# A change to a kernel

A Trainium2 kernel in raw Bass. Each change is traced through the code before it is run; then its result is given, and at the end why.

## The inputs

From the reference program:

~~~python
D_MODEL = 1024
BATCH = 1
SEQ = 512
DEPTH = 1
DEC_BATCH = 1
DEC_SEQ = 32
PAST_LEN = 1024
CHUNK = 64
LEFT_CHUNKS = 8
ATT_WINDOW = LEFT_CHUNKS * CHUNK
A_HEADS = 8
A_HEAD_DIM = 64
A_WIDTH = A_HEADS * A_HEAD_DIM
REL_CLIP = 128
R_HEADS = 4
R_KEY_DIM = 128
R_VAL_DIM = 128
R_WIDTH = R_HEADS * R_VAL_DIM
ROPE_BASE = 10000.0
D_FF = 4 * D_MODEL
NORM_EPS = 1e-6
GN_EPS = 1e-6
IN_SPLITS = (A_WIDTH, A_WIDTH, A_WIDTH, R_HEADS * R_KEY_DIM, R_HEADS * R_KEY_DIM, R_WIDTH, R_WIDTH, D_MODEL, D_MODEL)
IN_COLS = sum(IN_SPLITS)
IN_OFFSETS = tuple(int(o) for o in np.cumsum(IN_SPLITS)[:-1])
kernel_name = 'chunkband_relbias_attn_retention_hybrid_step'
_drawn_inputs = setup_inputs
def setup_inputs(seed: int = 0) -> dict:
    key = jax.random.key(seed)
    ks = jax.random.split(key, 18)
    def nrm(k, shape, scale):
        return scale * jax.random.normal(k, shape, jnp.float32)
    cache_len = min(ATT_WINDOW, PAST_LEN)
    return {
        'x_prompt': nrm(ks[0], (BATCH, SEQ, D_MODEL), 1.0),
        'x_sample': nrm(ks[1], (DEC_BATCH, DEC_SEQ, D_MODEL), 1.0),
        'cache_attn_k': nrm(ks[2], (DEPTH, DEC_BATCH, cache_len, A_HEADS, A_HEAD_DIM), 1.0),
        'cache_attn_v': nrm(ks[3], (DEPTH, DEC_BATCH, cache_len, A_HEADS, A_HEAD_DIM), 1.0),
        'state_retention': nrm(ks[4], (DEPTH, DEC_BATCH, R_HEADS, R_KEY_DIM, R_VAL_DIM), 1.0),
        'norm_mix_pre': 1.0 + nrm(ks[5], (DEPTH, D_MODEL), 0.05),
        'w_in': nrm(ks[6], (DEPTH, D_MODEL, IN_COLS), D_MODEL ** -0.5),
        'rel_bias_table': nrm(ks[7], (DEPTH, A_HEADS, 2 * REL_CLIP + 1), 0.5),
        'w_attn_out': nrm(ks[8], (DEPTH, A_WIDTH, D_MODEL), A_WIDTH ** -0.5),
        'w_ret_out': nrm(ks[9], (DEPTH, R_WIDTH, D_MODEL), R_WIDTH ** -0.5),
        'w_o': nrm(ks[10], (DEPTH, D_MODEL, D_MODEL), D_MODEL ** -0.5),
        'norm_mix_post': 1.0 + nrm(ks[11], (DEPTH, D_MODEL), 0.05),
        'norm_ffn_pre': 1.0 + nrm(ks[12], (DEPTH, D_MODEL), 0.05),
        'w_ff_up': nrm(ks[13], (DEPTH, D_MODEL, D_FF), D_MODEL ** -0.5),
        'w_ff_down': nrm(ks[14], (DEPTH, D_FF, D_MODEL), D_FF ** -0.5),
        'norm_ffn_post': 1.0 + nrm(ks[15], (DEPTH, D_MODEL), 0.05),
    }
def setup_inputs(seed=0):
    import zlib
    import numpy as np
    out = dict(_drawn_inputs(seed))
    spreads = {}
    factors = {}
    for name, (base, spread) in spreads.items():
        noise = np.random.default_rng([zlib.crc32(name.encode()), seed]).standard_normal(out[name].shape)
        drawn = base * np.exp(spread * noise) if base else spread * noise
        out[name] = jnp.asarray(drawn.astype(out[name].dtype))
    for name, factor in factors.items():
        out[name] = (out[name] * factor).astype(out[name].dtype)
    return out
~~~

## The kernel

This version passes the check below. Parts that the changes do not touch are left out, as marked.

~~~python
from contextlib import ExitStack
import concourse.bass as bass
import numpy as np
from concourse import mybir
D = 1024
P = 128
KT = D // P
SEQ, DEC = 512, 32
T = SEQ + DEC
HALF = T // 2
TILES = [(0, P), (P, P), (2 * P, P), (3 * P, P), (SEQ, DEC)]
AH, AD = 8, 64
PAIRS = AH // 2
CACHE = 512
RH, RD = 4, 128
CLIP = 128
TABLE = 2 * CLIP + 1
PAST = 1024
EPS = 1e-6
IN_COLS = 5632
D_FF = 4 * D
STAGE = 2 * P
RC = 136
NEG = -1.0e30
Z_AQ, Z_AK, Z_AV, Z_GATE, Z_SPARE, Z_RQ, Z_RK, Z_RV, Z_RG, Z_SLOTS = 0, 4, 8, 4, 12, 20, 24, 28, 32, 36
# ... lines 26 to 35 left out
    rope = np.zeros((P, 2, T), f)
# ... lines 37 to 51 left out
class Order:
    def __init__(self, eng, sem):
        self.eng, self.sem, self.base, self.n = eng, sem, 0, 0
    def after(self, ins):
        ins.then_inc(self.sem, 1)
        self.n += 1
        self.eng.wait_ge(self.sem, self.base + self.n)
    def flatten(self):
        self.base, self.n = self.base + self.n, 0
    def body(self, i, per):
        self.start = self.base
        self.base, self.n, self.per = self.start + i * per, 0, per
    def leave(self, count):
        assert self.n == self.per, (self.n, self.per)
        self.base, self.n = self.start + count * self.per, 0
def build(nc, a, outs):
    fp, fr = mybir.dt.float32, mybir.dt.float32r
    ALU, ACT, AX = mybir.AluOpType, mybir.ActivationFunctionType, mybir.AxisListType
    ctx = ExitStack()
    with ctx:
        def sem(name):
            return ctx.enter_context(nc.semaphore(name))
        arena_bytes = 212 * 1000
        arena = ctx.enter_context(nc.sbuf_tensor("arena", [P, arena_bytes // 4], fp))
        first = nc.sbuf_base - arena_bytes
        top = [first]
        def place(name, shape, dtype=fp, at=None):
            size = 4 * int(np.prod(shape[1:]))
            size += -size % 32
            where = top[0] if at is None else at
            if at is None:
                top[0] += size
                assert top[0] <= first + arena_bytes, (name, top[0] - first - arena_bytes)
            ends[name] = where + size
            return nc.alloc_sbuf_tensor_at(name, shape, dtype, offset=where)
# ... lines 87 to 100 left out
        rope = place("rope_sb", [P, 2, T])
# ... lines 102 to 119 left out
        bias = place("bias", [P, AH, 2 * P], at=z_at + 4 * T * Z_SPARE)
        kcT = place("kcT", [P, PAIRS, CACHE], at=ends["bias"])
        assert ends["kcT"] <= z_at + 4 * T * Z_RQ
        v_cache = place("v_cache", [P, 4, P])
        q_pad = place("q_pad", [P, 2, T])
# ... lines 125 to 129 left out
        v_nat = place("v_nat", [P, 5, P])
        att_nat = place("att_nat", [P, 5, P])
        neg_max = place("neg_max", [P, 8])
        row_sum = place("row_sum", [P, 8])
        row_inv = place("row_inv", [P, 8])
        att_end = top[0]
        top[0] = work_at
        head_c = place("head_c", [P, RC])
        gate_sig = place("gate_sig", [P, T])
        rq = place("rq", [P, T])
        rk = place("rk", [P, T])
        rv = place("rv", [P, T])
        rope_a = place("rope_a", [P, T])
        rope_b = place("rope_b", [P, T])
        rk_nat = place("rk_nat", [P, 5, P])
        rv_nat = place("rv_nat", [P, 5, P])
        ret_a = place("ret_a", [P, 4 * P + DEC])
        states = place("states", [P, 4, RD])
        state_new = place("state_new", [P, RD])
        ret_o = place("ret_o", [P, 5, RD])
        ret_n = place("ret_n", [P, 5, RD])
        gn_stats = place("gn_stats", [P, 5, 6])
        gn_mv = place("gn_mv", [P, 5, 2])
        gn_std = place("gn_std", [P, 5])
        gn_rstd = place("gn_rstd", [P, 5])
        top[0] = work_at
# ... lines 156 to 162 left out
        acc = [ctx.enter_context(nc.psum_tensor(f"acc{i}", [P, 2, 512], fp)) for i in range(2)]
        wk = ctx.enter_context(nc.psum_tensor("wk", [P, 2048], fp))
        wk_halves = [wk[:, 1024 * i:1024 * i + 1024].rearrange("p (n c) -> p n c", n=2) for i in range(2)]
        table_ext = nc.dram_tensor("table_ext", (AH, 3 * P), fp, kind="Internal").ap()
        ident_in, const_in = sem("ident_in"), sem("const_in")
        x_in = [sem(f"x_in{t}") for t in range(5)]
        w_in_sem = [sem("w_loaded0"), sem("w_loaded1")]
        cache_k_in, table_in, table_filled, table_out, hankel_in = (
            sem("cache_k_in"), sem("table_in"), sem("table_filled"), sem("table_out"), sem("hankel_in"))
        x_tr, x_copied, xg_ready, x_hi, x_lo, x_sum_act, x_sum_dve, var_clear = (
            sem("x_tr"), sem("x_copied"), sem("xg_ready"), sem("x_hi"), sem("x_lo"), sem("x_sum_act"), sem("x_sum_dve"), sem("var_clear"))
        kc_tr, kc_ready, bias_mm, bias_ready = sem("kc_tr"), sem("kc_ready"), sem("bias_mm"), sem("bias_ready")
        sum_mm, var_ready, std_ready, tok_rstd_ready, spread_mm, rstd_ready = (
            sem("sum_mm"), sem("var_ready"), sem("std_ready"), sem("tok_rstd_ready"), sem("spread_mm"), sem("rstd_ready"))
        hi_ready, lo_ready, mm_done, acc_free = sem("hi_ready"), sem("lo_ready"), sem("mm_done"), sem("acc_free")
        dve_order, act_order, pool_order = sem("dve_order"), sem("act_order"), sem("pool_order")
        pair_ready, kv_tr, k_nat_ready, v_nat_ready = sem("pair_ready"), sem("kv_tr"), sem("k_nat_ready"), sem("v_nat_ready")
        scores_mm, max_ready, probs_ready = sem("scores_mm"), sem("max_ready"), sem("probs_ready")
        pT_mm, pT_a, pT_b, pT_c = sem("pT_mm"), sem("pT_a"), sem("pT_b"), sem("pT_c")
        pv_mm, att_nat_ready, att_tr, attT_ready = sem("pv_mm"), sem("att_nat_ready"), sem("att_tr"), sem("attT_ready")
        k_out, v_out, v_cache_in = sem("k_out"), sem("v_out"), sem("v_cache_in")
        ret_const_in, gate_sig_ready, swish_ready, rotated = sem("ret_const_in"), sem("gate_sig_ready"), sem("swish_ready"), sem("rotated")
        ret_ready, rkv_tr, rk_nat_ready, rv_nat_ready = sem("ret_ready"), sem("rkv_tr"), sem("rk_nat_ready"), sem("rv_nat_ready")
        ret_s_mm, ret_a_ready, ret_o_mm, gn_var, gn_root = (
            sem("ret_s_mm"), sem("ret_a_ready"), sem("ret_o_mm"), sem("gn_var"), sem("gn_root"))
        ret_n_ready, ret_tr, retT_ready, state_out = sem("ret_n_ready"), sem("ret_tr"), sem("retT_ready"), sem("state_out")
        in_hi, in_lo, gates_ready, merge_ready, mid_hi_r, mid_lo_r = (
            sem("in_hi"), sem("in_lo"), sem("gates_ready"), sem("merge_ready"), sem("mid_hi_ready"), sem("mid_lo_ready"))
        sq_ready, sq_added = sem("sq_ready"), sem("sq_added")
        scaled_ready, x1_ready, h2_hi, h2_lo = sem("scaled_ready"), sem("x1_ready"), sem("h2_hi"), sem("h2_lo")
        relu2_ready, f_hi, f_lo = sem("relu2_ready"), sem("f_hi"), sem("f_lo")
        outT_ready, out_tr, y_stored, y_zero = sem("outT_ready"), sem("out_tr"), sem("y_stored"), sem("y_zero")
        out_nat = [sem("out_nat_even"), sem("out_nat_odd")]
        block = ctx.enter_context(nc.Block())
        CREDITS = {k_out: 32, v_out: 32, state_out: 32, attT_ready: 1, retT_ready: 1, ret_o_mm: 1, swish_ready: 1, sq_added: 2, f_lo: 2, acc_free: 2}
        G_RET, G_GATE, G_MERGE, G_WO, G_FFN = 3, 7, 11, 13, 15
        def halves(ap):
            return ap.rearrange("p (n c) -> p n c", n=2)
        def evacuated(eng, g, j):
            eng.wait_ge(acc_free, 4 * g + j + 3)
        w_in_v = a["w_in"].rearrange("(k p) n -> p k n", p=P)
        w_ao_v = a["w_attn_out"].rearrange("(k p) n -> p k n", p=P)
        w_ro_v = a["w_ret_out"].rearrange("(k p) n -> p k n", p=P)
        w_o_v = a["w_o"].rearrange("(k p) n -> p k n", p=P)
        w_up_v = a["w_ff_up"].rearrange("(k p) n -> p k n", p=P)
        w_dn_v = a["w_ff_down"].rearrange("(k p) n -> p k n", p=P)
        S_COL = {3: 0, 2: 512, 0: 896, 1: 1024, 4: 1504}
        P_COL = {0: 0, 1: P, 2: 3 * P, 3: 6 * P, 4: 10 * P}
        WIDTH = {0: P, 1: 2 * P, 2: 3 * P, 3: 4 * P, 4: CACHE + DEC}
        NEAR = {0: (0, P), 1: (0, 2 * P), 2: (P, 2 * P), 3: (2 * P, 2 * P), 4: (3 * P, P + DEC)}
        PT_COL = {3: 0, 2: 512, 0: 896, 1: 1024, 4: 1280}
        ORDER = (3, 2, 0, 1, 4)
        def x_psum(t):
            n = TILES[t][1]
            if t in (0, 1):
                return acc[t][:].rearrange("p n (k c) -> p (n k) c", k=4)
            if t in (2, 3):
                return wk[:, 1024 * (t - 2):1024 * (t - 1)].rearrange("p (k c) -> p k c", k=KT)
            return acc[0][:, 0, 0:KT * n].rearrange("p (k c) -> p k c", k=KT)
        def out_psum(m):
            return wk[:, 1024 * (m % 2):1024 * (m % 2) + 5 * P]
        @block.sync
        def _(sp):
# ... lines 226 to 228 left out
            def load(buf, src_a, src_b, col):
                sp.dma_start(w_raw[:, buf, 0:4, :], src_a[:, :, bass.ds(col, STAGE)]).then_inc(w_in_sem[buf], 16)
                sp.dma_start(w_raw[:, buf, 4:8, :], src_b[:, :, bass.ds(col, STAGE)]).then_inc(w_in_sem[buf], 16)
            def load_body(g, src_a, src_b, col):
                for buf in range(2):
                    sp.wait_ge(lo_ready, 4 * g - 2 + 2 * buf)
                    load(buf, src_a, src_b, col + STAGE * buf)
            load(0, w_in_v[:, 0:4], w_in_v[:, 4:8], 0)
            sp.dma_start(k_cache[:], a["cache_attn_k"].rearrange("(t p) c -> p t c", p=P)).then_inc(cache_k_in, 16)
            load(1, w_in_v[:, 0:4], w_in_v[:, 4:8], STAGE)
            sp.dma_start(rope[:], a["rope"]).then_inc(ret_const_in, 16)
            sp.dma_start(decay[:], a["decay"]).then_inc(ret_const_in, 16)
            sp.dma_start(state_in[:], a["state_retention"].rearrange("h d e -> d h e")).then_inc(ret_const_in, 16)
            with sp.Fori(1, G_MERGE) as g:
                load_body(g, w_in_v[:, 0:4], w_in_v[:, 4:8], 512 * g)
# ... lines 244 to 260 left out
        def _(pool):
            order = Order(pool, pool_order)
            pool.dma_start(table_row[:, 0:TABLE], a["rel_bias_table"]).then_inc(table_in, 16)
            pool.wait_ge(table_in, 16)
            pool.tensor_copy(table_row[:, TABLE:3 * P],
                             table_row[:, TABLE - 1:TABLE].to_broadcast([AH, 3 * P - TABLE])).then_inc(table_filled, 1)
            pool.wait_ge(table_filled, 1)
            pool.dma_start(table_ext, table_row[:]).then_inc(table_out, 16)
            pool.wait_ge(table_out, 16)
            pool.dma_start(hankel[:], bass.AP(table_ext.tensor, 1, [[1, P], [3 * P, AH], [1, 2 * P]])).then_inc(hankel_in, 16)
            pool.wait_ge(ret_const_in, 48)
            pool.wait_ge(acc_free, 2 + 4 * G_GATE)
            pool.wait_ge(attT_ready, PAIRS + 1)
            pool.wait_ge(k_out, 32 * PAIRS + 32)
            pool.wait_ge(v_out, 32 * PAIRS + 32)
            def row(slot):
                return z[:, bass.ds(slot, 1), :].rearrange("p a c -> p (a c)")
            def rotary(out, slot):
                order.after(pool.tensor_tensor(rope_a[:], row(slot), rope[:, 0, :], ALU.mult))
                for to, frm in ((0, RD // 2), (RD // 2, 0)):
                    ins = pool.tensor_tensor(rope_b[to:to + RD // 2, :],
                                             z[frm:frm + RD // 2, bass.ds(slot, 1), :].rearrange("p a c -> p (a c)"),
                                             rope[frm:frm + RD // 2, 1, :], ALU.mult)
                    order.after(ins)
                return pool.tensor_tensor(out[:], rope_a[:], rope_b[:], ALU.add)
            with pool.Fori(0, RH) as i:
                order.body(i, 7)
                pool.wait_ge(ret_o_mm, i + 1)
                order.after(rotary(rq, Z_RQ + i))
                rotary(rk, Z_RK + i).then_inc(rotated, 1)
                pool.wait_ge(rotated, i + 1)
                pool.wait_ge(gate_sig_ready, i + 1)
                pool.tensor_tensor(row(Z_RG + i), row(Z_RG + i), gate_sig[:], ALU.mult).then_inc(swish_ready, 1)
            order.leave(RH)
            pool.wait_ge(state_out, 32 * RH + 32)
            def add_squares(norm):
                if norm > 1:
                    pool.wait_ge(sum_mm, norm - 1)
                order.after(pool.memset(sqsum[:], 0.0))
                for m in range(KT):
                    k = KT * (norm - 1) + m
                    pool.wait_ge(sq_ready, k + 1)
                    ins = pool.tensor_tensor(sqsum[:], sqsum[:], sq[:, m % 2, :], ALU.add)
                    ins.then_inc(sq_added, 1)
                    pool.wait_ge(sq_added, k + 3)
            pool.wait_ge(mid_lo_r, KT)
            pool.memset(y_ffn[:], 0.0).then_inc(y_zero, 1)
            add_squares(1)
            pool.wait_ge(sum_mm, 1)
            order.after(pool.memset(sqsum[:], 0.0))
            for m in range(KT):
                pool.wait_ge(scaled_ready, m + 1)
                pool.tensor_tensor(xT[:, m, :], xT[:, m, :], scaled[:, m % 2, :], ALU.add).then_inc(x1_ready, 1)
                pool.wait_ge(sq_ready, KT + m + 1)
                pool.tensor_tensor(sqsum[:], sqsum[:], sq[:, m % 2, :], ALU.add).then_inc(sq_added, 1)
                pool.wait_ge(sq_added, KT + m + 3)
            add_squares(3)
            for m in range(KT):
                pool.wait_ge(scaled_ready, KT + m + 1)
                pool.tensor_tensor(y_ffn[:, m, :], xT[:, m, :], scaled[:, m % 2, :], ALU.add).then_inc(outT_ready, 1)
        @block.scalar
        def _(act):
            order = Order(act, act_order)
            def split_hi(u, v, wait_load=None):
                if wait_load is not None:
                    act.wait_ge(w_in_sem[v // 2], wait_load)
                act.activation(w_hi[:, v % 2], w_raw[:, v // 2, :, P * (v % 2):P * (v % 2) + P], ACT.Copy).then_inc(hi_ready, 1)
            def split_ahead(g, j):
                act.wait_ge(mm_done, 4 * g + j + 1)
                v = (j + 2) % 4
                split_hi(4 * g + j + 2, v, {0: 32 * (g + 1), 2: 32 * (g + 2)}.get(j))
# ... lines 332 to 350 left out
            def root(norm):
                act.wait_ge(var_ready, norm + 1)
                act.activation(tok_rstd[:, 0:5], tok_var[:, 0:5], ACT.Sqrt).then_inc(std_ready, 1)
            root(0)
            act.wait_ge(kc_tr, 1)
            act.activation(kcT[:], wk[:].rearrange("p (a b) -> p a b", a=PAIRS), ACT.Copy).then_inc(kc_ready, 1)
            with act.Fori(0, G_RET) as g:
                for j in range(4):
                    split_ahead(g, j)
            def exps(i, e):
                for k, t in enumerate(ORDER):
                    n = TILES[t][1]
                    if k in (0, 1, 3):
                        act.wait_ge(max_ready, 6 * i + 3 * e + (1, 2, 2, 3, 3)[k])
                    act.activation(probs[0:n, P_COL[t]:P_COL[t] + WIDTH[t]], wk[0:n, S_COL[t]:S_COL[t] + WIDTH[t]],
                                   ACT.Exp, bias=neg_max[0:n, t:t + 1], accum_out=row_sum[0:n, t:t + 1]).then_inc(probs_ready, 1)
            def probsT_copy(i, e):
                act.wait_ge(pT_mm, 6 * i + 3 * e + 2)
                act.activation(probsT[:, 512:1024], wk[:, 512:1024], ACT.Copy).then_inc(pT_b, 1)
            def store_kv(i):
                for nat, ready, stored, name in ((k_nat, k_nat_ready, k_out, "new_k"), (v_nat, v_nat_ready, v_out, "new_v")):
                    act.wait_ge(ready, i + 1)
                    act.dma_start(outs[name + "_prompt"].rearrange("(t p) c -> p t c", p=P)[:, :, bass.ds(P * i, P)],
                                  nat[:, 0:4, :]).then_inc(stored, 16)
                    act.dma_start(outs[name + "_sample"][:, bass.ds(P * i, P)], nat[0:DEC, 4, :]).then_inc(stored, 16)
            with act.Fori(0, PAIRS) as i:
                g = i + G_RET
                act.wait_ge(attT_ready, i + 1)
                act.dma_start(v_cache[:], a["cache_attn_v"].rearrange("(t p) c -> p t c", p=P)[:, :, bass.ds(P * i, P)])\
                    .then_inc(v_cache_in, 16)
                split_ahead(g, 0)
                act.wait_ge(kv_tr, i + 1)
                act.wait_ge(v_out, 32 * i + 32)
                act.activation(v_nat[:, 0:4, :], wk[:, 1024:1536].rearrange("p (t c) -> p t c", t=4), ACT.Copy)
                act.activation(v_nat[0:DEC, 4, :], wk[0:DEC, 1536:1664], ACT.Copy).then_inc(v_nat_ready, 1)
                split_ahead(g, 1)
                store_kv(i)
                exps(i, 0)
                probsT_copy(i, 0)
                split_ahead(g, 2)
                exps(i, 1)
                probsT_copy(i, 1)
                split_ahead(g, 3)
            act.wait_ge(attT_ready, PAIRS + 1)
            act.wait_ge(k_out, 32 * PAIRS + 32)
            act.wait_ge(v_out, 32 * PAIRS + 32)
            with act.Fori(0, RH) as i:
                g = i + G_GATE
                act.wait_ge(swish_ready, i + 1)
                split_ahead(g, 0)
                act.activation(gate_sig[:], z[:, bass.ds(Z_RG + i, 1), :].rearrange("p a c -> p (a c)"), ACT.Sigmoid)\
                    .then_inc(gate_sig_ready, 1)
                act.wait_ge(rkv_tr, i + 1)
                act.activation(rv_nat[:, 0:4, :], wk[:, 1024:1536].rearrange("p (t c) -> p t c", t=4), ACT.Copy)
                act.activation(rv_nat[0:DEC, 4, :], wk[0:DEC, 1536:1664], ACT.Copy).then_inc(rv_nat_ready, 1)
                split_ahead(g, 1)
                act.wait_ge(ret_a_ready, i + 1)
                act.dma_start(outs["new_state_prompt"][bass.ds(i, 1)].rearrange("h d e -> (h d) e"), states[:, 3, :]).then_inc(state_out, 16)
                act.dma_start(outs["new_state_sample"][bass.ds(i, 1)].rearrange("h d e -> (h d) e"), state_new[:]).then_inc(state_out, 16)
                split_ahead(g, 2)
                act.wait_ge(gn_var, i + 1)
                act.activation(gn_std[:, 0:4], gn_std[:, 0:4], ACT.Sqrt)
                act.activation(gn_std[0:DEC, 4:5], gn_std[0:DEC, 4:5], ACT.Sqrt).then_inc(gn_root, 1)
                split_ahead(g, 3)
            act.wait_ge(mm_done, 4 * G_MERGE)
            for k in range(KT):
                if k == 4:
                    act.wait_ge(retT_ready, RH + 1)
                if k == 0:
                    act.wait_ge(attT_ready, PAIRS + 1)
                act.activation(act_hi[:, k, :], z[:, k if k < 4 else Z_RQ + k - 4, :], ACT.Copy).then_inc(in_hi, 1)
            act.wait_ge(acc_free, 2 + 4 * G_MERGE)
            with act.Fori(0, 2) as i:
                for j in range(4):
# ... lines 425 to 431 left out
            with act.Fori(0, 2) as i:
                for j in range(4):
                    split_ahead(i + G_WO, j)
                    evacuated(act, i + G_WO, j)
                    act.wait_ge(sq_added, 4 * i + j + 1)
                    act.activation(sq[:, j % 2, :], y_mix[:, 4 * i + j, :], ACT.Square).then_inc(sq_ready, 1)
            root(1)
            for m in range(KT):
                act.wait_ge(x1_ready, m + 1)
                act.activation(act_hi[:, m, :], xT[:, m, :], ACT.Copy, scale=gains[:, 2, m:m + 1]).then_inc(h2_hi, 1)
                act.wait_ge(sq_added, KT + m + 1)
                act.activation(sq[:, m % 2, :], xT[:, m, :], ACT.Square).then_inc(sq_ready, 1)
            root(2)
            def up(c, i):
                for j in range(4):
                    g = G_FFN + 4 * c + i
                    split_ahead(g, j)
                    k = 8 * c + 4 * i + j
                    evacuated(act, g, j)
                    act.wait_ge(f_lo, k + 1)
                    ins = act.activation(relu2[:, j % 2, :], relu[:, j % 2, :], ACT.Square)
                    ins.then_inc(relu2_ready, 1)
                    act.wait_ge(relu2_ready, k + 1)
                    act.activation(mid_hi[:, 4 * i + j, :], relu2[:, j % 2, :], ACT.Copy).then_inc(f_hi, 1)
# ... lines 456 to 463 left out
            for m in range(KT):
                if m < KT - 2:
                    split_ahead(G_FFN + 14 + m // 4, m % 4)
                evacuated(act, G_FFN + 14 + m // 4, m % 4)
                act.wait_ge(sq_added, 2 * KT + m + 1)
                act.activation(sq[:, m % 2, :], y_ffn[:, m, :], ACT.Square).then_inc(sq_ready, 1)
            root(3)
# ... lines 471 to 475 left out
        def _(pe):
            def column_tile(g, j, hi, lo, kt=range(KT), dst=None, first_=True, last=True, before=None):
                dst = acc[j % 2] if dst is None else dst
                if first_:
                    pe.wait_ge(lo_ready, 4 * g + j + 1)
                    pe.wait_ge(acc_free, 4 * g + j + 1)
                ks = list(kt)
                for k in ks:
                    if before:
                        before(k)
                    for n in range(2):
                        cols = slice(HALF * n, HALF * n + HALF)
                        pe.matmul(dst[:, n, 0:HALF], w_hi[:, j % 2, k, :], hi[:, k, cols], start=(k == ks[0]), stop=False)
                    for n in range(2):
                        cols = slice(HALF * n, HALF * n + HALF)
                        pe.matmul(dst[:, n, 0:HALF], w_hi[:, j % 2, k, :], lo[:, k, cols], start=False, stop=False)
                    for n in range(2):
                        cols = slice(HALF * n, HALF * n + HALF)
                        ins = pe.matmul(dst[:, n, 0:HALF], w_lo[:, j % 2, k, :], hi[:, k, cols], start=False, stop=(k == ks[-1]))
                if last:
                    ins.then_inc(mm_done, 1)
            def tr(out, in_):
                n = in_.shape[0]
                return pe.transpose(out, in_, ident[0:n, 0:n])
# ... lines 500 to 514 left out
            def feature_sum(norm):
                for t, (s, n) in enumerate(TILES):
                    ins = pe.matmul(wk[0:n, 1024 + t:1025 + t], sqsum[:, s:s + n], ones[:, 0:1], start=True, stop=True)
                ins.then_inc(sum_mm, 1)
            def spread(norm):
                pe.wait_ge(tok_rstd_ready, norm + 1)
                for t, (s, n) in enumerate(TILES):
                    ins = pe.matmul(wk[:, s:s + n], tok_rstd[0:n, t:t + 1].to_broadcast([n, P]), ident[0:n, 0:n], start=True, stop=True)
                ins.then_inc(spread_mm, 1)
# ... lines 524 to 538 left out
            def scores(i, e):
                for t in ORDER:
                    s, n = TILES[t]
                    q = q_pad[:, e, s:s + n]
                    if t < 4:
                        ins = pe.matmul(wk[:, S_COL[t]:S_COL[t] + WIDTH[t]], q, k_pair[:, 0:WIDTH[t]], start=True, stop=True)
                    else:
                        pe.matmul(wk[0:n, 1504:1536], q, kcT[:, bass.ds(i, 1), 0:32].rearrange("p a c -> p (a c)"), start=True, stop=True)
                        pe.matmul(wk[0:n, 1536:2016], q, kcT[:, bass.ds(i, 1), 32:CACHE].rearrange("p a c -> p (a c)"), start=True, stop=True)
                        ins = pe.matmul(wk[0:n, 2016:2048], q, k_pair[:, SEQ:T], start=True, stop=True)
                ins.then_inc(scores_mm, 1)
# ... lines 550 to 575 left out
            def to_natural(src, col):
                for t, (s, n) in enumerate(TILES):
                    ins = tr(wk[0:n, col + P * t:col + P * t + P], src[:, s:s + n])
                return ins
            with pe.Fori(0, PAIRS) as i:
# ... lines 581 to 583 left out
                pe.wait_ge(bias_ready, 1)
                pe.wait_ge(attT_ready, i + 1)
                to_natural(k_pair, 0)
                to_natural(v_pair, 1024).then_inc(kv_tr, 1)
# ... lines 588 to 594 left out
                pe.wait_ge(att_nat_ready, 2 * i + 1)
                scores(i, 1)
                column_tile(g, 3, act_hi, act_lo)
                probs_times_v(i, 1)
                pe.wait_ge(att_nat_ready, 2 * i + 2)
                for t, (s, n) in enumerate(TILES):
                    ins = tr(wk[:, s:s + n], att_nat[0:n, t, :])
                ins.then_inc(att_tr, 1)
            with pe.Fori(0, RH) as i:
                g = i + G_GATE
                column_tile(g, 0, act_hi, act_lo)
                pe.wait_ge(ret_ready, i + 1)
                pe.wait_ge(rotated, i + 1)
                pe.wait_ge(retT_ready, i + 1)
                pe.wait_ge(attT_ready, PAIRS + 1)
                to_natural(rk, 0)
                to_natural(rv, 1024).then_inc(rkv_tr, 1)
                column_tile(g, 1, act_hi, act_lo)
                pe.wait_ge(rk_nat_ready, i + 1)
                pe.wait_ge(rv_nat_ready, i + 1)
                for t, (s, n) in enumerate(TILES):
                    pe.matmul(wk[0:n, s:s + n], rk[:, s:s + n], rq[:, s:s + n], start=True, stop=True)
                for t, (s, n) in enumerate(TILES):
                    ins = pe.matmul(wk[:, 1024 + RD * t:1024 + RD * t + RD], rk_nat[0:n, t, :], rv_nat[0:n, t, :], start=True, stop=True)
                ins.then_inc(ret_s_mm, 1)
                column_tile(g, 2, act_hi, act_lo)
                pe.wait_ge(ret_a_ready, i + 1)
                for t, (s, n) in enumerate(TILES):
                    out = wk[0:n, RD * t:RD * t + RD]
                    alone = t == 0
                    ins = pe.matmul(out, ret_a[0:n, s:s + n], rv_nat[0:n, t, :], start=True, stop=alone)
                    if t == 4:
                        ins = pe.matmul(out, rq[:, s:s + n], state_in[:, bass.ds(i, 1), :].rearrange("p a c -> p (a c)"), start=False, stop=True)
                    elif t:
                        ins = pe.matmul(out, rq[:, s:s + n], states[:, t - 1, :], start=False, stop=True)
                ins.then_inc(ret_o_mm, 1)
                column_tile(g, 3, act_hi, act_lo)
                pe.wait_ge(ret_n_ready, i + 1)
                for t, (s, n) in enumerate(TILES):
                    ins = tr(wk[:, 1024 + s:1024 + s + n], ret_n[0:n, t, :])
                ins.then_inc(ret_tr, 1)
            pe.wait_ge(retT_ready, RH + 1)
            with pe.Fori(0, 2) as i:
                for j in range(4):
                    def branch_ready(k):
                        pe.wait_ge(in_lo, k + 1)
                    column_tile(i + G_MERGE, j, act_hi, act_lo, range(4), last=False, before=branch_ready)
                    column_tile(i + G_MERGE, j, act_hi, act_lo, range(4, 8), dst=wk_halves[j % 2], first_=False, before=branch_ready)
            with pe.Fori(0, 2) as i:
                for j in range(4):
                    def merge_split(k):
                        pe.wait_ge(mid_lo_r, k + 1)
                    column_tile(i + G_WO, j, mid_hi, mid_lo, before=merge_split if j == 0 else None)
            pe.wait_ge(sq_added, KT + 2)
            feature_sum(1)
            spread(1)
            pe.wait_ge(sq_added, 2 * KT + 2)
            feature_sum(2)
            spread(2)
            def ffn(c, last):
                def h2_split(k):
                    pe.wait_ge(h2_lo, k + 1)
                with pe.Fori(0, 2) as i:
                    for j in range(4):
                        column_tile(G_FFN + 4 * c + i, j, act_hi, act_lo, before=h2_split if j == 0 else None)
                def hidden_split(k):
                    pe.wait_ge(f_lo, 8 * c + k + 3)
                with pe.Fori(0, 2) as i:
                    for j in range(4):
                        column_tile(G_FFN + 2 + 4 * c + i, j, mid_hi, mid_lo, before=hidden_split if j == 0 else None)
            with pe.Fori(0, 3) as c:
                ffn(c, False)
            ffn(3, True)
            pe.wait_ge(sq_added, 3 * KT + 2)
            feature_sum(3)
            spread(3)
# ... lines 671 to 680 left out
        def _(dve):
            order = Order(dve, dve_order)
            def copy(out, in_):
                return dve.tensor_scalar(out, in_, 1.0, None, ALU.mult)
            def split_lo(u, v):
                dve.wait_ge(hi_ready, u + 1)
                dve.tensor_tensor(w_lo[:, v % 2], w_raw[:, v // 2, :, P * (v % 2):P * (v % 2) + P],
                                  w_hi[:, v % 2].bitcast(fp), ALU.subtract).then_inc(lo_ready, 1)
            def split_ahead(g, j):
                split_lo(4 * g + j + 2, (j + 2) % 4)
            def to_z(g, j, slot):
                dve.wait_ge(mm_done, 4 * g + j + 1)
                dve.tensor_tensor(z[:, bass.ds(slot, 1), :].rearrange("p a (n c) -> p (a n) c", n=2),
                                  acc[j % 2][:, :, 0:HALF], halves(rstd[:]), ALU.mult).then_inc(acc_free, 1)
            dve.memset(tok_var[:], 1.0).then_inc(var_clear, 1)
            dve.memset(q_pad[:], 0.0)
            dve.wait_ge(const_in, 48)
            dve.wait_ge(var_clear, 1)
            for t, (s, n) in enumerate(TILES):
# ... lines 700 to 704 left out
                dve.tensor_tensor(xg[:, t % 2, :, 0:n], xT[:, :, s:s + n],
                                  gains[:, 0, :].unsqueeze(2).to_broadcast([P, KT, n]), ALU.mult).then_inc(xg_ready, 1)
                dve.wait_ge(x_hi, t + 1)
                dve.tensor_tensor(act_lo[:, :, s:s + n], xg[:, t % 2, :, 0:n], act_hi[:, :, s:s + n].bitcast(fp), ALU.subtract)\
# ... lines 709 to 712 left out
            def norm(n):
                if n:
                    dve.wait_ge(sum_mm, n)
                    dve.tensor_scalar(tok_var[:, 0:4], wk[:, 1024:1028], 1.0 / D, EPS, ALU.mult, ALU.add)
                    dve.tensor_scalar(tok_var[0:DEC, 4:5], wk[0:DEC, 1028:1029], 1.0 / D, EPS, ALU.mult, ALU.add).then_inc(var_ready, 1)
                else:
                    dve.wait_ge(x_sum_act, 2)
                    dve.wait_ge(x_sum_dve, 3)
                    dve.tensor_scalar(tok_var[:, 0:5], tok_var[:, 0:5], 1.0 / D, EPS, ALU.mult, ALU.add).then_inc(var_ready, 1)
                dve.wait_ge(std_ready, n + 1)
                dve.reciprocal(tok_rstd[:, 0:5], tok_rstd[:, 0:5]).then_inc(tok_rstd_ready, 1)
# ... lines 724 to 752 left out
            def probsT_copies(i, e):
                dve.wait_ge(pT_mm, 6 * i + 3 * e + 1)
                dve.tensor_copy(probsT[:, 0:512], wk[:, 0:512]).then_inc(pT_a, 1)
                dve.wait_ge(pT_mm, 6 * i + 3 * e + 3)
                dve.tensor_copy(probsT[:, 1024:1408], wk[:, 1024:1408])
                dve.tensor_copy(probsT[0:DEC, 1408:1440], wk[0:DEC, 1408:1440]).then_inc(pT_c, 1)
            def att_to_natural(i, e):
                dve.wait_ge(probs_ready, 10 * i + 5 * e + 5)
                dve.reciprocal(row_inv[:, 0:4], row_sum[:, 0:4])
                order.after(dve.reciprocal(row_inv[0:DEC, 4:5], row_sum[0:DEC, 4:5]))
                dve.wait_ge(pv_mm, 2 * i + e + 1)
                dve.tensor_tensor(att_nat[:, 0:4, AD * e:AD * e + AD], wk[:, 1536:1792].rearrange("p (t c) -> p t c", t=4),
                                  row_inv[:, 0:4].unsqueeze(2).to_broadcast([P, 4, AD]), ALU.mult)
                dve.tensor_scalar(att_nat[0:DEC, 4, AD * e:AD * e + AD], wk[0:DEC, 1792:1856], row_inv[0:DEC, 4:5], None, ALU.mult)\
                    .then_inc(att_nat_ready, 1)
            with dve.Fori(0, PAIRS) as i:
# ... lines 769 to 773 left out
                copy(k_pair[:], z[:, bass.ds(Z_AK + i, 1), :].rearrange("p a c -> p (a c)"))
                copy(v_pair[:], z[:, bass.ds(Z_AV + i, 1), :].rearrange("p a c -> p (a c)")).then_inc(pair_ready, 1)
                to_z(g, 0, Z_RQ + 4 * i)
                split_ahead(g, 0)
                dve.wait_ge(kv_tr, i + 1)
                dve.wait_ge(k_out, 32 * i + 32)
                dve.tensor_copy(k_nat[:, 0:4, :], wk[:, 0:512].rearrange("p (t c) -> p t c", t=4))
                dve.tensor_copy(k_nat[0:DEC, 4, :], wk[0:DEC, 512:640]).then_inc(k_nat_ready, 1)
                to_z(g, 1, Z_RQ + 4 * i + 1)
                split_ahead(g, 1)
                masked_max(i, 0)
                probsT_copies(i, 0)
                att_to_natural(i, 0)
                to_z(g, 2, Z_RQ + 4 * i + 2)
                split_ahead(g, 2)
                masked_max(i, 1)
                probsT_copies(i, 1)
                att_to_natural(i, 1)
                dve.wait_ge(att_tr, i + 1)
                copy(z[:, bass.ds(i, 1), :].rearrange("p a c -> p (a c)"), wk[:, 0:T]).then_inc(attT_ready, 1)
                to_z(g, 3, Z_RQ + 4 * i + 3)
                split_ahead(g, 3)
            order.leave(PAIRS)
            with dve.Fori(0, RH) as i:
                g = i + G_GATE
                order.body(i, 8)
                copy(head_c[:], decay[:, bass.ds(i, 1), :].rearrange("p a c -> p (a c)"))
                copy(rv[:], z[:, bass.ds(Z_RV + i, 1), :].rearrange("p a c -> p (a c)")).then_inc(ret_ready, 1)
                to_z(g, 0, Z_GATE + 4 * i)
                split_ahead(g, 0)
                dve.wait_ge(rkv_tr, i + 1)
                dve.tensor_scalar(rk_nat[:, 0:4, :], wk[:, 0:512].rearrange("p (t c) -> p t c", t=4), head_c[:, P + 1:P + 2], None, ALU.mult)
                dve.tensor_scalar(rk_nat[0:DEC, 4, :], wk[0:DEC, 512:640], head_c[0:DEC, P + 2:P + 3], None, ALU.mult).then_inc(rk_nat_ready, 1)
                to_z(g, 1, Z_GATE + 4 * i + 1)
                split_ahead(g, 1)
                dve.wait_ge(ret_s_mm, i + 1)
                dve.wait_ge(state_out, 32 * i + 32)
                dve.tensor_tensor(ret_a[:, 0:SEQ].rearrange("p (t c) -> p t c", t=4), wk[:, 0:SEQ].rearrange("p (t c) -> p t c", t=4),
                                  head_c[:, 0:P].unsqueeze(1).to_broadcast([P, 4, P]), ALU.mult)
                dve.tensor_tensor(ret_a[0:DEC, SEQ:T], wk[0:DEC, SEQ:T], head_c[0:DEC, 0:DEC], ALU.mult)
                order.after(dve.tensor_copy(states[:, 0, :], wk[:, 1024:1024 + RD]))
                for t in range(1, 4):
                    order.after(dve.scalar_tensor_tensor(states[:, t, :], states[:, t - 1, :], head_c[:, P + 3:P + 4],
                                                         wk[:, 1024 + RD * t:1024 + RD * t + RD], ALU.mult, ALU.add))
                dve.scalar_tensor_tensor(state_new[:], state_in[:, bass.ds(i, 1), :].rearrange("p a c -> p (a c)"), head_c[:, P + 4:P + 5],
                                         wk[:, 1536:1536 + RD], ALU.mult, ALU.add).then_inc(ret_a_ready, 1)
                to_z(g, 2, Z_GATE + 4 * i + 2)
                dve.wait_ge(ret_o_mm, i + 2)
                dve.tensor_scalar(ret_o[:, 0:4, :], wk[:, 0:SEQ].rearrange("p (t c) -> p t c", t=4), head_c[:, P:P + 1], None, ALU.mult)
                order.after(dve.tensor_scalar(ret_o[0:DEC, 4, :], wk[0:DEC, SEQ:SEQ + RD], head_c[0:DEC, P:P + 1], None, ALU.mult))
                for t, (s, n) in enumerate(TILES):
                    ins = dve.bn_stats(gn_stats[0:n, t, :], ret_o[0:n, t, :])
                order.after(ins)
                split_ahead(g, 2)
                for t, (s, n) in enumerate(TILES):
                    ins = dve.bn_aggr(gn_mv[0:n, t, :], gn_stats[0:n, t, :])
                order.after(ins)
                dve.tensor_scalar(gn_std[:, 0:4], gn_mv[:, 0:4, 1], EPS, None, ALU.add)
                dve.tensor_scalar(gn_std[0:DEC, 4:5], gn_mv[0:DEC, 4, 1:2], EPS, None, ALU.add).then_inc(gn_var, 1)
                dve.wait_ge(gn_root, i + 1)
                dve.reciprocal(gn_rstd[:, 0:4], gn_std[:, 0:4])
                order.after(dve.reciprocal(gn_rstd[0:DEC, 4:5], gn_std[0:DEC, 4:5]))
                for t, (s, n) in enumerate(TILES):
                    ins = dve.tensor_scalar(ret_n[0:n, t, :], ret_o[0:n, t, :], gn_mv[0:n, t, 0:1], gn_rstd[0:n, t:t + 1],
                                            ALU.subtract, ALU.mult)
                ins.then_inc(ret_n_ready, 1)
                to_z(g, 3, Z_GATE + 4 * i + 3)
                split_ahead(g, 3)
                dve.wait_ge(ret_tr, i + 1)
                dve.wait_ge(swish_ready, i + 2)
                dve.tensor_tensor(z[:, bass.ds(Z_RQ + i, 1), :].rearrange("p a c -> p (a c)"), wk[:, 1024:1024 + T],
                                  z[:, bass.ds(Z_RG + i, 1), :].rearrange("p a c -> p (a c)"), ALU.mult).then_inc(retT_ready, 1)
            order.leave(RH)
            for k in range(KT):
                dve.wait_ge(in_hi, k + 1)
                dve.tensor_tensor(act_lo[:, k, :], z[:, k if k < 4 else Z_RQ + k - 4, :], act_hi[:, k, :].bitcast(fp), ALU.subtract)\
                    .then_inc(in_lo, 1)
            with dve.Fori(0, 2) as i:
                for j in range(4):
                    m = 4 * i + j
                    dve.wait_ge(gates_ready, m + 1)
                    dve.wait_ge(mm_done, 4 * G_MERGE + m + 1)
                    dve.tensor_tensor(halves(part_a[:]), acc[j % 2][:, :, 0:HALF],
                                      z[:, bass.ds(Z_GATE + m, 1), :].rearrange("p a (n c) -> p (a n) c", n=2), ALU.mult)
                    ins = dve.tensor_tensor(halves(part_b[:]), wk_halves[j % 2][:, :, 0:HALF],
                                            z[:, bass.ds(Z_GATE + KT + m, 1), :].rearrange("p a (n c) -> p (a n) c", n=2), ALU.mult)
                    ins.then_inc(acc_free, 1)
                    evacuated(dve, i + G_MERGE, j)
                    dve.tensor_tensor(merged[:, j % 2, :], part_a[:], part_b[:], ALU.add).then_inc(merge_ready, 1)
                    split_ahead(i + G_MERGE, j)
                    dve.wait_ge(mid_hi_r, m + 1)
                    dve.tensor_tensor(mid_lo[:, bass.ds(m, 1), :].rearrange("p a c -> p (a c)"), merged[:, j % 2, :],
                                      mid_hi[:, bass.ds(m, 1), :].rearrange("p a c -> p (a c)").bitcast(fp), ALU.subtract).then_inc(mid_lo_r, 1)
            with dve.Fori(0, 2) as i:
                for j in range(4):
                    dve.wait_ge(mm_done, 4 * (i + G_WO) + j + 1)
                    copy(y_mix[:, bass.ds(4 * i + j, 1), :].rearrange("p a (n c) -> p (a n) c", n=2),
                                    acc[j % 2][:, :, 0:HALF]).then_inc(acc_free, 1)
                    split_ahead(i + G_WO, j)
            norm(1)
            def h2_low(m):
                dve.wait_ge(h2_hi, m + 1)
                dve.scalar_tensor_tensor(act_lo[:, m, :], xT[:, m, :], gains[:, 2, m:m + 1], act_hi[:, m, :].bitcast(fp),
                                         ALU.mult, ALU.subtract).then_inc(h2_lo, 1)
            for m in range(KT):
                if m >= 2:
# ... lines 880 to 886 left out
            def up(c, i):
                for j in range(4):
                    g = G_FFN + 4 * c + i
                    k = 8 * c + 4 * i + j
                    dve.wait_ge(mm_done, 4 * g + j + 1)
                    dve.scalar_tensor_tensor(halves(relu[:, j % 2, :]), acc[j % 2][:, :, 0:HALF], 0.0, halves(rstd[:]),
                                             ALU.max, ALU.mult).then_inc(acc_free, 1)
                    split_ahead(g, j)
                    dve.wait_ge(f_hi, k + 1)
                    dve.tensor_tensor(mid_lo[:, bass.ds(4 * i + j, 1), :].rearrange("p a c -> p (a c)"), relu2[:, j % 2, :],
                                      mid_hi[:, bass.ds(4 * i + j, 1), :].rearrange("p a c -> p (a c)").bitcast(fp), ALU.subtract).then_inc(f_lo, 1)
            def down_tile(g, j, m, ahead=True):
                dve.wait_ge(mm_done, 4 * g + j + 1)
                y = y_ffn[:, bass.ds(m, 1), :].rearrange("p a (n c) -> p (a n) c", n=2)
                dve.tensor_tensor(y, y, acc[j % 2][:, :, 0:HALF], ALU.add).then_inc(acc_free, 1)
                if ahead:
                    split_ahead(g, j)
# ... lines 904 to 915 left out
            def natural(m):
                dve.wait_ge(out_tr, m + 1)
                dve.tensor_copy(y_out[:, 0:4, P * m:P * m + P], out_psum(m)[:, 0:SEQ].rearrange("p (t c) -> p t c", t=4))
                dve.tensor_copy(y_out[0:DEC, 4, P * m:P * m + P], out_psum(m)[0:DEC, SEQ:5 * P]).then_inc(out_nat[0], 1)
# ... lines 920 to 927 left out
_INS = ['x_prompt', 'x_sample', 'cache_attn_k', 'cache_attn_v', 'state_retention', 'w_in', 'rel_bias_table',
        'w_attn_out', 'w_ret_out', 'w_o', 'w_ff_up', 'w_ff_down']
_GAINS = ['norm_mix_pre', 'norm_mix_post', 'norm_ffn_pre', 'norm_ffn_post']
_OUTS = [("y_prompt", (1, SEQ, D)), ("y_sample", (1, DEC, D)), ("new_k_prompt", (SEQ, AH * AD)), ("new_v_prompt", (SEQ, AH * AD)),
         ("new_state_prompt", (RH, RD, RD)), ("new_k_sample", (DEC, AH * AD)), ("new_v_sample", (DEC, AH * AD)),
         ("new_state_sample", (RH, RD, RD))]
def kernel(**inputs):
# ... lines 935 to 949 left out
    args = {n: nc.dram_tensor("in_" + n, a.shape, mybir.dt.from_np(a.dtype), kind="ExternalInput").ap() for n, a in arrays.items()}
    outs = {n: nc.dram_tensor("out_" + n, s, mybir.dt.float32, kind="ExternalOutput").ap() for n, s in _OUTS}
# ... lines 952 to 958 left out
~~~

## The check

Each version is built for the chip and then run in the instruction-level simulator with its race detector on. The run must end, and the outputs must be finite and agree with the reference within bounds. A version can fail by a data race, a semaphore race, a deadlock, NaN or inf, wrong values, a read of memory that it has not written, or a refusal by the build. The simulator fills memory that was never written with NaN and refuses most reads of bytes that still belong to an earlier tile.

## Change 1, to the kernel above

~~~diff
--- before.py
+++ after.py
@@ -139,8 +139,9 @@
         rq = place("rq", [P, T])
         rk = place("rk", [P, T])
         rv = place("rv", [P, T])
-        rope_a = place("rope_a", [P, T])
-        rope_b = place("rope_b", [P, T])
+        rope_q = place("rope_q", [P, T])
+        rope_k = place("rope_k", [P, T])
+        gate_row = place("gate_row", [P, T])
         rk_nat = place("rk_nat", [P, 5, P])
         rv_nat = place("rv_nat", [P, 5, P])
         ret_a = place("ret_a", [P, 4 * P + DEC])
@@ -181,7 +182,8 @@
         pT_mm, pT_a, pT_b, pT_c = sem("pT_mm"), sem("pT_a"), sem("pT_b"), sem("pT_c")
         pv_mm, att_nat_ready, att_tr, attT_ready = sem("pv_mm"), sem("att_nat_ready"), sem("att_tr"), sem("attT_ready")
         k_out, v_out, v_cache_in = sem("k_out"), sem("v_out"), sem("v_cache_in")
-        ret_const_in, gate_sig_ready, swish_ready, rotated = sem("ret_const_in"), sem("gate_sig_ready"), sem("swish_ready"), sem("rotated")
+        ret_const_in, gate_sig_ready, swish_ready, q_rotated = sem("ret_const_in"), sem("gate_sig_ready"), sem("swish_ready"), sem("q_rotated")
+        q_copied, gate_copied = sem("q_copied"), sem("gate_copied")
         ret_ready, rkv_tr, rk_nat_ready, rv_nat_ready = sem("ret_ready"), sem("rkv_tr"), sem("rk_nat_ready"), sem("rv_nat_ready")
         ret_s_mm, ret_a_ready, ret_o_mm, gn_var, gn_root = (
             sem("ret_s_mm"), sem("ret_a_ready"), sem("ret_o_mm"), sem("gn_var"), sem("gn_root"))
@@ -194,7 +196,7 @@
         outT_ready, out_tr, y_stored, y_zero = sem("outT_ready"), sem("out_tr"), sem("y_stored"), sem("y_zero")
         out_nat = [sem("out_nat_even"), sem("out_nat_odd")]
         block = ctx.enter_context(nc.Block())
-        CREDITS = {k_out: 32, v_out: 32, state_out: 32, attT_ready: 1, retT_ready: 1, ret_o_mm: 1, swish_ready: 1, sq_added: 2, f_lo: 2, acc_free: 2}
+        CREDITS = {k_out: 32, v_out: 32, state_out: 32, attT_ready: 1, retT_ready: 1, sq_added: 2, f_lo: 2, acc_free: 2}
         G_RET, G_GATE, G_MERGE, G_WO, G_FFN = 3, 7, 11, 13, 15
         def halves(ap):
             return ap.rearrange("p (n c) -> p n c", n=2)
@@ -273,24 +275,15 @@
             pool.wait_ge(attT_ready, PAIRS + 1)
             pool.wait_ge(k_out, 32 * PAIRS + 32)
             pool.wait_ge(v_out, 32 * PAIRS + 32)
-            def row(slot):
-                return z[:, bass.ds(slot, 1), :].rearrange("p a c -> p (a c)")
-            def rotary(out, slot):
-                order.after(pool.tensor_tensor(rope_a[:], row(slot), rope[:, 0, :], ALU.mult))
+            with pool.Fori(0, RH) as i:
+                order.body(i, 3)
+                pool.wait_ge(q_copied, i + 1)
                 for to, frm in ((0, RD // 2), (RD // 2, 0)):
-                    ins = pool.tensor_tensor(rope_b[to:to + RD // 2, :],
-                                             z[frm:frm + RD // 2, bass.ds(slot, 1), :].rearrange("p a c -> p (a c)"),
-                                             rope[frm:frm + RD // 2, 1, :], ALU.mult)
-                    order.after(ins)
-                return pool.tensor_tensor(out[:], rope_a[:], rope_b[:], ALU.add)
-            with pool.Fori(0, RH) as i:
-                order.body(i, 7)
-                pool.wait_ge(ret_o_mm, i + 1)
-                order.after(rotary(rq, Z_RQ + i))
-                rotary(rk, Z_RK + i).then_inc(rotated, 1)
-                pool.wait_ge(rotated, i + 1)
+                    order.after(pool.tensor_tensor(rope_q[to:to + RD // 2, :], rq[frm:frm + RD // 2, :], rope[frm:frm + RD // 2, 1, :], ALU.mult))
+                order.after(pool.tensor_tensor(rq[:], rq[:], rope[:, 0, :], ALU.mult))
+                pool.tensor_tensor(rq[:], rq[:], rope_q[:], ALU.add).then_inc(q_rotated, 1)
                 pool.wait_ge(gate_sig_ready, i + 1)
-                pool.tensor_tensor(row(Z_RG + i), row(Z_RG + i), gate_sig[:], ALU.mult).then_inc(swish_ready, 1)
+                pool.tensor_tensor(gate_row[:], gate_row[:], gate_sig[:], ALU.mult).then_inc(swish_ready, 1)
             order.leave(RH)
             pool.wait_ge(state_out, 32 * RH + 32)
             def add_squares(norm):
@@ -391,15 +384,11 @@
                 exps(i, 1)
                 probsT_copy(i, 1)
                 split_ahead(g, 3)
-            act.wait_ge(attT_ready, PAIRS + 1)
-            act.wait_ge(k_out, 32 * PAIRS + 32)
-            act.wait_ge(v_out, 32 * PAIRS + 32)
             with act.Fori(0, RH) as i:
                 g = i + G_GATE
-                act.wait_ge(swish_ready, i + 1)
                 split_ahead(g, 0)
-                act.activation(gate_sig[:], z[:, bass.ds(Z_RG + i, 1), :].rearrange("p a c -> p (a c)"), ACT.Sigmoid)\
-                    .then_inc(gate_sig_ready, 1)
+                act.wait_ge(gate_copied, i + 1)
+                act.activation(gate_sig[:], gate_row[:], ACT.Sigmoid).then_inc(gate_sig_ready, 1)
                 act.wait_ge(rkv_tr, i + 1)
                 act.activation(rv_nat[:, 0:4, :], wk[:, 1024:1536].rearrange("p (t c) -> p t c", t=4), ACT.Copy)
                 act.activation(rv_nat[0:DEC, 4, :], wk[0:DEC, 1536:1664], ACT.Copy).then_inc(rv_nat_ready, 1)
@@ -604,12 +593,12 @@
                 g = i + G_GATE
                 column_tile(g, 0, act_hi, act_lo)
                 pe.wait_ge(ret_ready, i + 1)
-                pe.wait_ge(rotated, i + 1)
                 pe.wait_ge(retT_ready, i + 1)
                 pe.wait_ge(attT_ready, PAIRS + 1)
                 to_natural(rk, 0)
                 to_natural(rv, 1024).then_inc(rkv_tr, 1)
                 column_tile(g, 1, act_hi, act_lo)
+                pe.wait_ge(q_rotated, i + 1)
                 pe.wait_ge(rk_nat_ready, i + 1)
                 pe.wait_ge(rv_nat_ready, i + 1)
                 for t, (s, n) in enumerate(TILES):
@@ -794,11 +783,22 @@
                 to_z(g, 3, Z_RQ + 4 * i + 3)
                 split_ahead(g, 3)
             order.leave(PAIRS)
+            dve.wait_ge(ret_const_in, 48)
+            dve.wait_ge(k_out, 32 * PAIRS + 32)
+            dve.wait_ge(v_out, 32 * PAIRS + 32)
             with dve.Fori(0, RH) as i:
                 g = i + G_GATE
-                order.body(i, 8)
+                order.body(i, 9)
+                def row(slot, frm=0, to=P):
+                    return z[frm:to, bass.ds(slot, 1), :].rearrange("p a c -> p (a c)")
+                copy(rq[:], row(Z_RQ + i)).then_inc(q_copied, 1)
+                for to, frm in ((0, RD // 2), (RD // 2, 0)):
+                    dve.tensor_tensor(rope_k[to:to + RD // 2, :], row(Z_RK + i, frm, frm + RD // 2), rope[frm:frm + RD // 2, 1, :], ALU.mult)
+                order.after(dve.tensor_tensor(rk[:], row(Z_RK + i), rope[:, 0, :], ALU.mult))
+                dve.tensor_tensor(rk[:], rk[:], rope_k[:], ALU.add)
+                copy(rv[:], row(Z_RV + i)).then_inc(ret_ready, 1)
                 copy(head_c[:], decay[:, bass.ds(i, 1), :].rearrange("p a c -> p (a c)"))
-                copy(rv[:], z[:, bass.ds(Z_RV + i, 1), :].rearrange("p a c -> p (a c)")).then_inc(ret_ready, 1)
+                copy(gate_row[:], row(Z_RG + i)).then_inc(gate_copied, 1)
                 to_z(g, 0, Z_GATE + 4 * i)
                 split_ahead(g, 0)
                 dve.wait_ge(rkv_tr, i + 1)
@@ -818,7 +818,7 @@
                 dve.scalar_tensor_tensor(state_new[:], state_in[:, bass.ds(i, 1), :].rearrange("p a c -> p (a c)"), head_c[:, P + 4:P + 5],
                                          wk[:, 1536:1536 + RD], ALU.mult, ALU.add).then_inc(ret_a_ready, 1)
                 to_z(g, 2, Z_GATE + 4 * i + 2)
-                dve.wait_ge(ret_o_mm, i + 2)
+                dve.wait_ge(ret_o_mm, i + 1)
                 dve.tensor_scalar(ret_o[:, 0:4, :], wk[:, 0:SEQ].rearrange("p (t c) -> p t c", t=4), head_c[:, P:P + 1], None, ALU.mult)
                 order.after(dve.tensor_scalar(ret_o[0:DEC, 4, :], wk[0:DEC, SEQ:SEQ + RD], head_c[0:DEC, P:P + 1], None, ALU.mult))
                 for t, (s, n) in enumerate(TILES):
@@ -840,9 +840,9 @@
                 to_z(g, 3, Z_GATE + 4 * i + 3)
                 split_ahead(g, 3)
                 dve.wait_ge(ret_tr, i + 1)
-                dve.wait_ge(swish_ready, i + 2)
+                dve.wait_ge(swish_ready, i + 1)
                 dve.tensor_tensor(z[:, bass.ds(Z_RQ + i, 1), :].rearrange("p a c -> p (a c)"), wk[:, 1024:1024 + T],
-                                  z[:, bass.ds(Z_RG + i, 1), :].rearrange("p a c -> p (a c)"), ALU.mult).then_inc(retT_ready, 1)
+                                  gate_row[:], ALU.mult).then_inc(retT_ready, 1)
             order.leave(RH)
             for k in range(KT):
                 dve.wait_ge(in_hi, k + 1)
~~~

### Trace

**Step 1. The diff, hunk by hunk.**
- Placement: `rope_a`, `rope_b` become `rope_q`, `rope_k`; `gate_row` [P, 544] is new.
- Semaphores: `rotated` becomes `q_rotated`; `q_copied` and `gate_copied` are new.
- `CREDITS`: `ret_o_mm` and `swish_ready` lose their credit of 1.
- Pool: rotates only `rq`, in place, with `order.body(i, 3)`, and gates `gate_row`.
- Act: loses three waits before the loop and the `swish_ready` wait; the sigmoid reads `gate_row` after `gate_copied`.
- PE: `rotated` leaves the first group, and `q_rotated` guards the score matmuls.
- DVE: new waits, copies of `rq`, `rv`, `head_c`, `gate_row`, rotation of `rk`, and `order.body(i, 9)`.
- DVE: waits become `ret_o_mm, i + 1` and `swish_ready, i + 1`; the final multiply reads `gate_row`.

**Step 2. Space.** The growth is one row of 544·4 = 2176 bytes per partition. The printed retention buffers sum to 544 + 7·2176 + 5120 + 2176 + 2048 + 512 + 5120 + 256 = 31008 bytes. `work_at` and some placements are left out, so the arena total cannot be formed. The growth is small.

**Step 3. Order counts.** Pool has two half products and one in-place product under `order.after`: 3, matching. DVE had the first state copy, three state updates, `ret_o`, `bn_stats`, `bn_aggr` and the reciprocal: 8. The rotation of `rk` adds one: 9. Both `leave` assertions hold.

**Step 4. Pool's in-place rotation.** Could `rq` be overwritten before both halves are read? The two `rope_q` products each end in `order.after`, and only then is `rq[:] * rope[:, 0, :]` written and awaited. The cross-half reads span Q7 cores. The Trainium skill's GPSIMD Engine Reference says consecutive Pool instructions are no barrier between cores and require a completion wait; these waits supply it. The final add reads complete `rope_q` and `rq`. Closed.

**Step 5. `rq` between engines.** DVE copies it and increments `q_copied`; Pool waits for i + 1, and PE waits for `q_rotated` i + 1. At trip i + 1 DVE rewrites `rq` after having waited for `ret_o_mm, i + 1`, which covers both PE readers and, through PE's `q_rotated` wait, Pool. Values at trips 0, 2 and 3 are 1, 3 and 4, reachable without the credit. Closed.

**Step 6. DVE's rotation of `rk`.** Both inputs of each half product start at 64, then both at 0, so no input pair starts in different quadrants. The output starts at the other half. All operands are fp32 in SBUF. `order.after` on the following product precedes the add; DVE's in-order queue makes that later completion cover the two `rope_k` writes. PE obtains `rk` through `ret_ready` on the later `rv` copy. Rewriting `rk` next trip follows `ret_s_mm`. Closed.

**Step 7. Gate path.** The chain is DVE `gate_copied`, Act `gate_sig_ready`, Pool `swish_ready`, DVE's final multiply. Can Act overwrite `gate_sig` while Pool reads it, now that the swish wait is gone? For trip i + 1 Act waits for `gate_copied, i + 2`, which DVE issues only after `dve.wait_ge(swish_ready, i + 1)`. That closes it. `gate_row` is likewise rewritten only after that wait. No cycle appears: Act's first split needs PE's first column tile, PE's next work needs `ret_ready`, and Pool needs `q_copied`, none of which wait for swish.

**Step 8. Reused attention memory.** DVE waited for `pv_mm`, `probs_ready` and `att_tr` in the last attention trip, then for `k_out` and `v_out` at 32·4 + 32 = 160, and `ret_const_in` at 48. Act's new writes in retention follow `gate_copied`, so its removed waits are inherited. Later, Act waits for `retT_ready, RH + 1` before the merge loop. Closed on printed lines.

**Step 9. z slots.** Slot 32 is written at attention trip 3 by `to_z(g, 0, ...)` and read by DVE at retention trip 0. Several `order.after` waits lie between. Slots 33 to 35 are read in later trips. Closed.

**Step 10. `head_c`.** Formerly the copy to `head_c` preceded the `rv` copy carrying `ret_ready`. Now the order is:
`copy(rv[:], ...).then_inc(ret_ready, 1)`
`copy(head_c[:], decay[...])`
`copy(gate_row[:], ...).then_inc(gate_copied, 1)`.
The first reader is `dve.tensor_scalar(rk_nat[:, 0:4, :], ..., head_c[:, P + 1:P + 2], ...)`. Which wait before it proves that the `head_c` write finished?

For trip 0, g = 7:
- `mm_done` ≥ 29 comes from PE's column tile, needing `lo_ready` ≥ 29 and `acc_free` ≥ 29. Both increments precede this trip's DVE work.
- `hi_ready` ≥ 31 comes from Act's `split_ahead(7, 0)`, which waits for `mm_done` and a weight load and precedes Act's `gate_copied` wait.
- `rkv_tr` ≥ 1 comes from PE after `ret_ready` ≥ 1, `retT_ready` ≥ 1 and `attT_ready` ≥ 5. Here `ret_ready` is attached to the `rv` copy, before `head_c`.

The increments covering `head_c` are `gate_copied`, the new `acc_free` 31 and `lo_ready` 31. PE's column tile 1, after `rkv_tr`, needs only `acc_free` 30 and `lo_ready` 30. None of the covering increments returns to DVE before the read.

**Step 11. Does DVE's own queue close this?** The Trainium skill's VectorE: DVE Perf Modes page says the DRAIN does not make a same-engine read-after-write safe, including a per-partition scalar operand. It also reports that one intervening DVE op removed the measured stale read. Here the gate copy, `to_z` and `split_lo` intervene, so a stale value on silicon is unlikely. They are still not a completion wait, and a race check by semaphores has no edge from write to read. The kernel's explicit wait after `row_inv`, before a further `pv_mm` wait, follows the same discipline. The pair stays unordered at every trip.

**Step 12. Later `head_c` readers.** The `ret_a` product follows `ret_s_mm`, whose PE work waited for `rk_nat_ready`; that DVE completion covers the copy. Only the two `rk_nat` scalings are exposed.

**Step 13. Weighing.** Counts, credits, gate chain and Pool rotation close. The one open place is `head_c`, whose write lost its route through `ret_ready` and `rkv_tr`. Its missing edge exists on every schedule, at retention trip 0. The forecast is a data race on `head_c` between two DVE instructions; the remaining doubt is whether the intervening instructions satisfy the detector.

Verdict before the run: it fails with a data race (chance of passing: 24 in 100).

### Result

The version failed with a data race.

~~~text
RaceCondition: Single-core race (core 0)
READ(head_c_92) without proper synchronization with prior op WRITE(head_c_92) which is DVE instruction #249, but this READ is only synchronized with DVE instructions through #248.
Prior Instruction I-4184 : DVE TensorScalarPtr out=[dt.float32@head_c_92_set:[[136, 128], [1, 136]]] in=[dt.float32@decay_sb_63_set:R[DVE_tmp_4189][[544, 128], [1, 136]], 1] op0=AluOpType.mult reverse0=False op1=AluOpType.bypass reverse1=False apply_transpose=False is_tensor_scalar_addr=False is_scalar_tensor_tensor=False is_tensor_tensor_scan=False negate_second_output=False 
Current Instruction I-4225 : DVE TensorScalarPtr wait:S[rkv_tr]>=R[DVE_tmp_4222] out=[dt.float32@rk_nat_100_set:[[640, 128], [1, 512]]] in=[dt.float32@wk_set:[[2048, 128], [1, 512]], dt.float32@head_c_92_set+129:[[136, 128], [1, 1]]] op0=AluOpType.mult reverse0=False op1=AluOpType.bypass reverse1=False apply_transpose=False is_tensor_scalar_addr=False is_scalar_tensor_tensor=False is_tensor_tensor_scan=False negate_second_output=False 
~~~

## Trying a fix

Step 10 found this fault: DVE instruction #249 is its `head_c` copy, and the read of `head_c` at +129, waiting on `rkv_tr`, is covered only through #248, its `rv` copy carrying `ret_ready`. Putting the `head_c` copy ahead of that increment restores the edge.

~~~diff
--- before.py
+++ after.py
@@ -797,6 +797,6 @@
                 order.after(dve.tensor_tensor(rk[:], row(Z_RK + i), rope[:, 0, :], ALU.mult))
                 dve.tensor_tensor(rk[:], rk[:], rope_k[:], ALU.add)
+                copy(head_c[:], decay[:, bass.ds(i, 1), :].rearrange("p a c -> p (a c)"))
                 copy(rv[:], row(Z_RV + i)).then_inc(ret_ready, 1)
-                copy(head_c[:], decay[:, bass.ds(i, 1), :].rearrange("p a c -> p (a c)"))
                 copy(gate_row[:], row(Z_RG + i)).then_inc(gate_copied, 1)
                 to_z(g, 0, Z_GATE + 4 * i)
~~~

With the swap, `ret_ready` follows the `head_c` copy in DVE's queue, PE waits for it before `rkv_tr`, and both `rk_nat` scalings wait for `rkv_tr`. No count, credit or byte changes, and `order.body(i, 9)` still holds. Rotation, gate chain and buffer reuse trace as ordered on the printed lines. The remaining risk is a second race hidden behind this stop, perhaps against memory placed on left-out lines; it weighs little. Chance of passing: 90 in 100.

The patched version passed the check.

The pass confirms that `ret_ready` now covers the `head_c` copy. The patch cures the fault and gives up no part of the rotation or gate change: `ret_ready` only comes one copy later, in the order that the starting kernel had; the patched version was not run on a chip. The try calls #248 the `rv` copy, but "through #248" names no instruction, so that is an inference from code order.

## Why change 1 failed

The deciding rule is that a VectorE read of what VectorE itself wrote needs a wait or an explicit drain that covers the write; the check applies it, and the VectorE page says the DRAIN after every DVE op gives no such safety. Before the change `head_c` was copied ahead of the `rv` copy, so `ret_ready` and `rkv_tr` covered it. That page measured one intervening DVE op as removing the stale read on trn2; here three calls intervene, so likely only the checker objects.

The trace in hindsight. Steps 10 and 11 decided it, and the run bears out the missing edge that they name; it does not test what step 11 says of silicon. For g = 7 their numbers hold: `mm_done` 29, `hi_ready` 31, and column tile 1 needs `acc_free` 30 and `lo_ready` 30 while the covering values are 31. The 31008 bytes and the order counts 3 and 9 also hold. In step 7, "none of which wait for swish" holds only within one trip: from trip 1 on, DVE issues `q_copied` and `ret_ready` after its wait for the previous trip's `swish_ready`, which still makes no cycle. The failing run settles the doubt left in step 13: intervening DVE instructions do not satisfy the detector. Step 2 left the arena total open because placements are left out; the failing run got past the build, and the patched version adds no bytes.

To carry over. When instructions are reordered around one that carries a semaphore increment, list each write that relied on it and check that it still stands at or before that increment, or before another that returns to the reader. This applies also when writer and reader are both on DVE.
